# A change to a kernel

A Trainium2 kernel in raw Bass for eight cores. Each change is traced through the code before it is run; then its result is given, and at the end why.

## The inputs

From the reference program:

~~~python
D_MODEL = 1024
BATCH = 8
SEQ = 2048
DEPTH = 1
DEC_BATCH = 128
DEC_SEQ = 1
PAST_LEN = 16384
PAGE_SIZE = 128
D_MIX = D_MODEL
HEAD_DIM = 64
D_A = D_MIX // 2
D_B = D_MIX - D_A
N_GROUPS_A = D_A // HEAD_DIM
N_GROUPS_B = D_B // HEAD_DIM
K_A = 31
K_B = 3
D_FF = 2816
D_IN = 2 * D_A + 3 * D_B
LN_EPS = 1e-5
ALPHA = (2 * DEPTH) ** 0.25
BETA = (8 * DEPTH) ** -0.25
kernel_name = "hybrid_conformer_shortconv_decoder_step"
def setup_inputs(seed: int = 0) -> dict:
    key = jax.random.key(seed)
    ks = iter(jax.random.split(key, 32))
    f32 = jnp.float32
    def nrm(shape, scale):
        return jax.random.normal(next(ks), shape, f32) * scale
    def gain(shape):
        return 1.0 + nrm(shape, 0.02)
    L = DEPTH
    return {
        "x_prompt": nrm((BATCH, SEQ, D_MODEL), 1.0),
        "x_sample": nrm((DEC_BATCH, DEC_SEQ, D_MODEL), 1.0),
        "state_conv_a": nrm((L, DEC_BATCH, K_A - 1, D_A), 0.5),
        "state_conv_b": nrm((L, DEC_BATCH, K_B - 1, D_B), 0.5),
        "ln_f1_g": gain((L, D_MODEL)),
        "ln_f1_b": nrm((L, D_MODEL), 0.02),
        "f1_wg": nrm((L, D_MODEL, D_FF), D_MODEL ** -0.5),
        "f1_wu": nrm((L, D_MODEL, D_FF), D_MODEL ** -0.5),
        "f1_wd": nrm((L, D_FF, D_MODEL), BETA * D_FF ** -0.5),
        "w_in": nrm((L, D_MODEL, D_IN), D_MODEL ** -0.5),
        "b_in": nrm((L, D_IN), 0.02),
        "w_dw_a": nrm((L, K_A, D_A), K_A ** -0.5),
        "b_dw_a": nrm((L, D_A), 0.02),
        "ln_conv_g": gain((L, D_A)),
        "ln_conv_b": nrm((L, D_A), 0.02),
        "w_dw_b": nrm((L, K_B, D_B), K_B ** -0.5),
        "w_o": nrm((L, D_MIX, D_MODEL), BETA * D_MIX ** -0.5),
        "b_o": nrm((L, D_MODEL), 0.02),
        "ln_mix_g": gain((L, D_MODEL)),
        "ln_mix_b": nrm((L, D_MODEL), 0.02),
        "f2_wg": nrm((L, D_MODEL, D_FF), D_MODEL ** -0.5),
        "f2_wu": nrm((L, D_MODEL, D_FF), D_MODEL ** -0.5),
        "f2_wd": nrm((L, D_FF, D_MODEL), BETA * D_FF ** -0.5),
        "ln_f2_g": gain((L, D_MODEL)),
        "ln_f2_b": nrm((L, D_MODEL), 0.02),
    }
~~~

## The kernel

This version passes the check below. Parts that the changes do not touch are left out, as marked.

~~~python
import contextlib
import numpy as np
import concourse.bass as bass
import concourse.mybir as mybir
from concourse.bass_utils import run_bass_kernel_spmd
F32 = mybir.dt.float32
BF16 = mybir.dt.bfloat16
AF = mybir.ActivationFunctionType
ALU = mybir.AluOpType
AX = mybir.AxisListType
D = 1024
FF = 2816
# ... lines 13 to 17 left out
SEQ = 2048
NS = 16
KA = 31
KB = 3
NCORE = 8
BLK = 1024
# ... lines 24 to 26 left out
NWIN = 4
NXR = 5
NT = 17
NTOK = SEQ + NS
UW = 544
C_BIN = 0
C_WA = C_BIN + NIC
C_BA = C_WA + 4 * KA
C_LG = C_BA + 4
# ... lines 36 to 43 stand in the diff
    ENGS = ("pe", "act", "dve", "pool", "sp")
    def __init__(self, nc, stack):
        self.nc = nc
        self.stack = stack
        self.ops = []
        self.lastw = {}
        self.readers = {}
        self.dma_cnt = {}
        self.sems = {}
        self.eng_ops = {e: [] for e in self.ENGS}
# ... lines 54 to 57 left out
    def op(self, eng, fn, reads=(), writes=(), dma=None):
        o = _Op()
        o.eng = eng
        o.fn = fn
        o.inc = False
        o.waits = []
        o.count = 0
        oid = len(self.ops)
        deps = {}
        for r in reads:
            w = self.lastw.get(r)
            if w is not None:
                deps[w] = True
        for wt in writes:
            w = self.lastw.get(wt)
            if w is not None and w not in deps:
                deps[w] = False
            for rd in self.readers.get(wt, ()):
                if rd not in deps:
                    deps[rd] = False
        deps.pop(oid, None)
        o.deps = deps
        if dma is not None:
            self.dma_cnt[dma] = self.dma_cnt.get(dma, 0) + 16
            o.dma = (dma, self.dma_cnt[dma])
            self.sem(dma)
        else:
            o.dma = None
        for r in reads:
            self.readers.setdefault(r, []).append(oid)
        for wt in writes:
            self.lastw[wt] = oid
            self.readers[wt] = []
        o.idx = len(self.eng_ops[eng])
        self.eng_ops[eng].append(o)
        self.ops.append(o)
        return oid
    def finalize(self, final_wait_eng="sp"):
# ... lines 96 to 100 left out
        for o in self.ops:
# ... lines 102 to 120 left out
            for s, v in dma_w.items():
                seen_dma[e][s] = v
                o.waits.append(("dma", s, v))
            for f, idx in eng_w.items():
# ... lines 125 to 127 left out
                o.waits.append(("eng", f, prod))
# ... lines 129 to 137 left out
        def body_for(ename):
            def body(eng):
                for o in self.eng_ops[ename]:
# ... lines 141 to 145 left out
                    ins = o.fn(eng)
                    if o.dma is not None:
                        ins.then_inc(sems[o.dma[0]], 16)
                    elif o.inc:
                        ins.then_inc(esem[ename], 1)
# ... lines 151 to 160 left out
def build_nc():
    nc = bass.Bass("TRN2", target_bir_lowering=False)
    dt = nc.dram_tensor
    def din(name, shape):
        return dt(name, list(shape), F32, kind="ExternalInput").ap()
# ... lines 166 to 172 left out
    sca = din("sca", [NS * 30, DA])
    scb = din("scb", [NS * 2, DA])
    scat = din("scat", [128, 4 * NS * 30])
    scbt = din("scbt", [128, 4 * NS * 2])
    wgu = [din("wgu1", [NFC, 128, 2 * KC * 128]), din("wgu2", [NFC, 128, 2 * KC * 128])]
    wdd = [din("wd1", [FF, D]), din("wd2", [FF, D])]
    win = din("win", [NIC, 128, KC * 128])
    wod = din("wo", [D, D])
    lnbc = din("lnbc", [6, 128, D])
# ... lines 182 to 188 stand in the diff
    ys = dout("ys", [NS, D])
    nap = dout("nap", [128, 4, 30])
    nbp = dout("nbp", [128, 4, 2])
    nas = dout("nas", [NS * 29, DA])
    nasl = dout("nasl", [128, 4, NS])
    nbs = dout("nbs", [NS, DA])
    nbsl = dout("nbsl", [128, 4, NS])
    sca3 = sca.rearrange("(s j) c -> s j c", j=30)
    nas3 = nas.rearrange("(s j) c -> s j c", j=29)
    scb3 = scb.rearrange("(s j) c -> s j c", j=2)
    stack = contextlib.ExitStack()
    with stack:
        def sb(name, shape, dtype):
            return stack.enter_context(nc.sbuf_tensor("sb_" + name, list(shape), dtype))
        P = Prog(nc, stack)
# ... lines 204 to 210 stand in the diff
        xA = sb("xA", [128, 4, KC, 256], BF16)
        xB = sb("xB", [128, KC, NTOK - BLK], BF16)
        ring = sb("ring", [128, NSLOT, 2 * KC * 128], BF16)
        wring = sb("wring", [128, NWIN, KC * 128], BF16)
        wo = sb("wo", [128, KC, D], BF16)
        xr = sb("xr", [128, NXR, D], F32)
        xb = sb("xb", [128, 2, D], BF16)
        sg = sb("sg", [128, 2, 512], F32)
        stt = sb("stt", [128, 4, 2, 6], F32)
        mv = sb("mv", [128, 4, 4], F32)
        sttc = sb("sttc", [128, 4, 6], F32)
        mvc = sb("mvc", [128, 4, 4], F32)
        hbg = sb("hbg", [128, 4], F32)
        haloU = sb("haloU", [128, 4, 30], BF16)
# ... lines 225 to 227 left out
        accS = sb("accS", [128, 4, NS], F32)
# ... lines 229 to 236 left out
        WDC = 1024
        class Carve:
            def __init__(self, lo, hi):
                self.o, self.hi = lo, hi
# ... lines 241 to 245 left out
            def bf(self, n):
                a = RW[:, 2 * self.o:2 * self.o + n]
                self.o += (n + 1) // 2
                assert self.o <= self.hi, (self.o, self.hi)
                return a
        c0 = Carve(0, 5 * WDC)
        sgm = c0.f32(2 * 512).rearrange("p (s t) -> p s t", s=2)
# ... lines 253 to 259 stand in the diff
        accBS = c0.f32(4 * NS).rearrange("p (c t) -> p c t", c=4)
        c1 = Carve(5 * WDC, 11 * WDC)
        accA = c1.f32(8 * 512).rearrange("p (s c t) -> p s c t", s=2, c=4)
        catB = c1.bf(8 * 512).rearrange("p (s c t) -> p s c t", s=2, c=4)
        xnc = wring[:, 0:2, :].bitcast(F32)
        catA = wring[:, 2:4, :].rearrange("p s (c t) -> p (s c) t", c=2)
        WR = [("wring", i) for i in range(NWIN)]
        sgx = dgb[:, 0, 0:512].bitcast(F32)
# ... lines 268 to 272 left out
        ps = stack.enter_context(nc.psum_tensor("ps", [128, 8 * 512], F32))
        psb = ps[:].bitcast(BF16)
        def pst(b, n=1):
            return [("ps", b + i) for i in range(n)]
        def bank(b, n=512):
            return ps[:, b * 512:b * 512 + n]
        class Rot:
            def __init__(self, items):
                self.items, self.i = list(items), 0
            def __call__(self):
                v = self.items[self.i % len(self.items)]
# ... lines 284 to 290 stand in the diff
            ub.items, ub.i = list(items), 0
        sgr = Rot(range(2))
        sgmr = Rot(range(2))
        xrr = Rot(range(NXR))
        xbr = Rot(range(2))
        mvr = Rot(range(4))
        mvcr = Rot(range(4))
        dgr = Rot(range(2))
        def cc(col):
# ... lines 300 to 305 stand in the diff
            if tok0 >= BLK:
                return xB[:, k, tok0 - BLK:tok0 - BLK + n]
            (p, o) = divmod(tok0, 256)
            if o + n <= 256:
                return xA[:, p, k, o:o + n]
            assert o == 0 and n == 512
            return xA[:, p:p + 2, k, :]
        def xall(tok0, n):
            if tok0 >= BLK:
# ... lines 315 to 321 left out
        def fetch_wgu(i, parts=1):
            if i < len(wgu_seq):
# ... lines 324 to 326 left out
                for q in range(parts):
                    P.op("pool", lambda e, q=q: e.dma_start(out=ring[:, s, q * m:(q + 1) * m],
                                                            in_=wgu[w][f][:, q * m:(q + 1) * m], max_dma_last_dim=8192),
                         writes=[("ring", s, 0), ("ring", s, 1)] if parts == 1 else [("ring", s, q)],
                         dma="ring%d_%d" % (s, q))
# ... lines 332 to 358 left out
        def load_xr(t, src, rtok=()):
            rtok = list(rtok) + list(gate[0])
            s = xrr()
            n = tok(t)[1]
            P.op("sp", lambda e: e.dma_start(out=xr[:n, s, :], in_=src), reads=list(rtok), writes=[("xr", s)],
                 dma="xr_ld%d" % s)
            return s
# ... lines 366 to 373 left out
        def xpose_from(t, src, rtoks, bk):
            (tok0, n) = tok(t)
            def pe(e):
                for k in range(KC):
                    ins = e.transpose(out=psb[:, bk * 1024 + k * n: bk * 1024 + (k + 1) * n],
                                      in_=src[:n, k * 128:(k + 1) * 128], identity=ident_bf[:n, :n])
                return ins
# ... lines 381 to 393 left out
        def ln_head(t, s, bk, in_scale, eps, s2=None):
# ... lines 395 to 470 left out
        def store_xr(t, s, dst, wtok=()):
            n = tok(t)[1]
            P.op("sp", lambda e: e.dma_start(out=dst, in_=xr[:n, s, :]), reads=[("xr", s)], writes=list(wtok),
                 dma="xr_st%d" % s)
        def spill(which, t):
            (tok0, n) = tok(t)
            return xsp[which][tok0:tok0 + n, :]
# ... lines 478 to 525 left out
        def down(which, b, in_scale, eps, final, npar=0, aux=None):
            tl = [b * 8 + i for i in range(8)]
# ... lines 528 to 530 left out
            src = (lambda t: (x_src(t), ())) if which == 0 else (lambda t: (spill(1, t), [("x2", t)]))
            slots = {}
            pairs = {}
# ... lines 534 to 541 left out
            def mms(i, lo, hi, h_outer=False):
                t = tl[i]
                (tok0, n) = tok(t)
                l0 = tok0 - b * BLK
                yb = pairs[i]
                def pe(e, hs):
                    for f in range(lo, hi):
                        for h in hs:
                            ins = e.matmul(ps[:n, (yb + h) * 512:(yb + h + 1) * 512], lhsT=hT[:, f, l0:l0 + n],
                                           rhs=wd[:, f, h * 512:(h + 1) * 512], start=(f == 0), stop=(f == NFC - 1))
                    return ins
                def peq(e):
                    for f in range(lo, hi):
                        for j in range(4):
                            ins = e.matmul(ps[32 * j:32 * j + NS, yb * 512:yb * 512 + 256], lhsT=hT[:, f, l0:l0 + NS],
                                           rhs=wd[:, f, 256 * j:256 * j + 256], start=(f == 0), stop=(f == NFC - 1),
                                           tile_position=(0, 32 * j))
# ... lines 559 to 563 left out
                elif h_outer:
                    for a, n2, bk in ((0, 512, yb), (512, 256, yb + 1), (768, 256, 2)):
                        def pec(e, a=a, n2=n2, bk=bk):
                            for f in range(lo, hi):
                                ins = e.matmul(bank(bk, n2)[:n], lhsT=hT[:, f, l0:l0 + n],
# ... lines 569 to 577 left out
            for i, t in enumerate(tl):
# ... lines 579 to 585 left out
                    for c in range(0, NFC, 2):
                        mms(i, c, c + 2)
                else:
                    mms(i, 0, NFC, h_outer=(final and b == 1 and i == len(tl) - 1))
                while len(pend) > (1 if late is None else 0) and not final:
                    xpose(*pend.pop(0), tb())
# ... lines 592 to 598 stand in the diff
                def fin_tail(i, ctx):
                    t = tl[i]
                    if not final:
                        c = ln_tail2(ctx)
                        store_xr(t, slots[i], spill(0, t), [("x1", t)])
# ... lines 604 to 611 stand in the diff
                    pre(i + nsk)
                    continue
                if i == len(tl) - 1:
                    ctx = ln_head(t, slots[i], pairs[i], in_scale, eps)
                    return pend, lambda: pend.append(fin_tail(i, ctx))
                pend.append(fin(i))
                if late is not None:
                    pend.append(fin(*late))
                    late = None
                pre(i + nsk)
        def block_C(b):
            MC = ["RMC"]
            out = []
# ... lines 625 to 634 stand in the diff
            def proj(slot, tok0, n, bk):
                def pe(e):
                    for k in range(KC):
                        ins = e.matmul(bank(bk, n), lhsT=wring[:, slot, k * 128:(k + 1) * 128],
                                       rhs=xcol(k, tok0, n), start=(k == 0), stop=(k == KC - 1))
                    return ins
                P.op("pe", pe, reads=[("wring", slot)] + xtoks(tok0, n), writes=pst(bk))
            def tB(ch, p, sl):
                s1, s2 = sl
                P.op("dve", lambda e: e.tensor_copy(out=V[:, 0:2], in_=haloV[:, ch, :]),
                     reads=[("haloV", ch)] + MC, writes=["Vh"])
                for (tok0, n, pieces) in gs(p):
                    b1, b2, q = cb5(), cb5(), sgmr()
# ... lines 648 to 652 left out
                    for (lo, m, o) in pieces:
                        dst, wt = (VSb[:, ch, :], [("VS", ch)]) if o is None else (V[:, 2 + o:2 + o + m], halves("V", o, m))
# ... lines 655 to 668 left out
                if has_s(p):
                    cb3 = CB[:, ch, :].rearrange("p (s j) -> p s j", j=2)
                    P.op("dve", lambda e: e.tensor_scalar(out=accBS[:, ch, :], in0=cb3[:, :, 0], scalar1=cc(wb), scalar2=None,
                                                          op0=ALU.mult), reads=["CB", "cst"] + MC, writes=[("accBS", ch)])
                    P.op("dve", lambda e: e.scalar_tensor_tensor(
                        out=accBS[:, ch, :], in0=cb3[:, :, 1], scalar=cc(wb + 1), in1=accBS[:, ch, :],
                        op0=ALU.mult, op1=ALU.add), reads=["CB", "cst", ("accBS", ch)] + MC, writes=[("accBS", ch)])
                    P.op("dve", lambda e: e.scalar_tensor_tensor(
                        out=accBS[:, ch, :], in0=VSb[:, ch, :], scalar=cc(wb + 2), in1=accBS[:, ch, :],
# ... lines 678 to 686 stand in the diff
                    proj(s2, tok0, n, b2)
                    P.op("act", lambda e, n=n, b1=b1, q=q: e.activation(
                        out=sgm[:, q, :n], in_=bank(b1, n), func=AF.Tanh, scale=0.5, bias=hbg[:, ch:ch + 1]),
                        reads=pst(b1) + ["hbg"] + MC, writes=[("sgm", q)])
                    P.op("dve", lambda e, n=n, q=q: e.tensor_scalar(out=sgm[:, q, :n], in0=sgm[:, q, :n], scalar1=0.5,
# ... lines 692 to 751 stand in the diff
                        out=accS[:, ch, :], in0=USb[:, ch, :], scalar=cc(wa + 30), in1=redS[:, ch, :],
                        op0=ALU.mult, op1=ALU.add), reads=[("US", ch), ("redS", ch), "cst"] + MC, writes=[("accS", ch)])
                    P.op("dve", lambda e: e.tensor_scalar(out=accS[:, ch, :], in0=accS[:, ch, :], scalar1=cc(C_BA + ch),
                                                          scalar2=None, op0=ALU.add),
                         reads=[("accS", ch), "cst"], writes=[("accS", ch)])
            sl = {}
            def get(key, *fos):
                sl[key] = [next_win(fo) for fo in fos]
# ... lines 760 to 762 left out
            for ch in range(4):
# ... lines 764 to 777 left out
                def g0(ch=ch):
                    get("G", 8 + ch)
                    tG(ch, 0, sl["G"][0])
                def b1(ch=ch):
                    tB(ch, 1, sl["B"])
                    fw(2)
                    rep_in(ch, 1)
                def g1(ch=ch):
                    tG(ch, 1, sl["G"][0])
                    fw(1)
                out += [a0, a1]
# ... lines 789 to 795 stand in the diff
            b, par = u // 2, u % 2
# ... lines 797 to 821 stand in the diff
                                                      op0=ALU.add), reads=[("mvc", m)], writes=[("vec", m)])
                P.op("pool", lambda e: e.tensor_tensor(out=mvc[:n, m, 2:3], in0=mvc[:n, m, 3:4], in1=neghalf[:n, 0:1],
                                                       op=ALU.pow), reads=[("vec", m), "neghalf"], writes=[("rsc", m)])
# ... lines 825 to 838 stand in the diff
                def pe(e):
                    for ch in range(4):
                        ins = e.transpose(out=ps[:, bk * 512 + ch * n: bk * 512 + (ch + 1) * n],
                                          in_=xnc[:n, sl, ch * 128:(ch + 1) * 128], identity=ident[:n, :n])
                    return ins
                P.op("pe", pe, reads=[("xnc", sl), "ident"] + WR, writes=pst(bk))
                for ch in range(4):
                    dst = catA[:, ch, l0(t):l0(t) + n] if t < 16 else catS[:, ch, :]
                    wt = ("catA", ch, t % 4) if t < 16 else ("catS", ch)
# ... lines 848 to 851 left out
            def S3(t):
# ... lines 853 to 857 left out
                def peq(e):
                    for k in (4, 5, 6, 7, 0, 1, 2, 3):
                        for j in range(4):
                            ins = e.matmul(ps[32 * j:32 * j + NS, 4 * 512:4 * 512 + 256], lhsT=catS[:, k, :],
                                           rhs=wo[:, k, 256 * j:256 * j + 256], start=(k == 4), stop=(k == 3),
                                           tile_position=(0, 32 * j))
                    return ins
                def pe(e):
                    for k in (4, 5, 6, 7, 0, 1, 2, 3):
                        for h in range(2):
                            ins = e.matmul(ps[:n, (4 + h) * 512:(5 + h) * 512], lhsT=lhs(k),
                                           rhs=wo[:, k, h * 512:(h + 1) * 512], start=(k == 4), stop=(k == 3))
                    return ins
                rt = [("catS", k) for k in range(8)] if t == 16 else \
                    [("catA", k, t % 4) for k in range(4)] + [("catB", (par, k), h) for k in range(4) for h in range(2)]
# ... lines 873 to 884 stand in the diff
                    xbs[k] = cast_xb(tl[k], xslot[k])
# ... lines 886 to 892 stand in the diff
                        s2 = quarter_gather(4)
                        def late(k=k, s2=s2):
                            ctxs[k] = ln_head(tl[k], xslot[k], 4, ALPHA, EPS, s2)
                            finish(k)
                        left.append(late)
                        left.append(lambda k=k: xpose(tl[k], xbs[k], tb()))
                for k in at(i, 5, True):
                    xpose(tl[k], xbs[k], mb())
                for k in at(i, 4, True):
                    xbs[k] = cast_xb(tl[k], xslot[k])
                for k in at(i, 3, True):
                    finish(k)
                for k in at(i, 2, True):
                    ctxs[k] = ln_head(tl[k], xslot[k], 4, ALPHA, EPS)
# ... lines 907 to 913 stand in the diff
            P.op("pool", lambda e: e.dma_start(out=wo[:, 2 * q:2 * q + 2, :],
                                               in_=wod[256 * q:256 * q + 256, :].rearrange("(k p) d -> p k d", p=128)),
                 writes=[("wo", q)], dma="wo%d" % q)
        left = []
        def mixer(b, w, pend, lead, gC, gE):
# ... lines 919 to 927 left out
            if b == 1:
                def outs():
                    for src, dst, rt, key in ((haloV, nbp, "haloV", "st_nbp"), (VSb, nbsl, "VS", "st_nbs1"),
                                              (lastU, nap, "lastU", "st_nap"), (USb, nasl, "US", "st_nas1")):
                        P.op("sp", lambda e, src=src, dst=dst: e.dma_start(out=dst, in_=src[:, :, :]),
                             reads=[(rt, c) for c in range(4)] + ["RMC"], dma=key)
                side.append((outs, 0.0))
            e_a, e_b = unit_E(2 * b), unit_E(2 * b + 1)
            loads = [lambda i=i: load_wd(w, i) for i in range(11)]
# ... lines 937 to 944 stand in the diff
            else:
                side[-2] = (side[-2][0], 0.0)
            side.append((lambda: ([mode(k) for k in WR], mode("RMC"), banks(0, 1, 2)), 0.0))
            side.append((ea.pop(0)[1], gC))
            order = []
            while ea and ea[0][0] != "B5":
                order.append(("a",) + ea.pop(0))
# ... lines 952 to 984 left out
        def sample_state():
# ... lines 986 to 992 left out
            def chan(ch):
# ... lines 994 to 997 left out
                P.op("dve", lambda e: e.tensor_reduce(out=redS[:, ch, :], in_=prod.rearrange("p (s j) -> p s j", j=30),
                                                      axis=AX.X, op=ALU.add), reads=["prod"] + hrow(20), writes=[("redS", ch)])
            out.append(lambda: [chan(ch) for ch in range(4)])
            return out
        def fetch_xt(j):
            t0, n, src = (BLK + 512 * j, 512, xtb[j]) if j < 2 else (SEQ, NS, xts)
# ... lines 1004 to 1018 left out
        P.op("act", lambda e: e.activation(out=dummy[0:1, 4:5], in_=dummy[0:1, 5:6], func=AF.Silu), reads=["dummy_act"],
             writes=["dummy_act2"])
        P.op("dve", lambda e: e.memset(haloU[:], 0.0), writes=[("haloU", c) for c in range(4)])
        P.op("dve", lambda e: e.memset(haloV[:], 0.0), writes=[("haloV", c) for c in range(4)])
        P.op("dve", lambda e: e.memset(neghalf[:], -0.5), writes=["neghalf"])
        for m in RMS:
# ... lines 1025 to 1031 stand in the diff
        def consts2():
            P.op("dve", lambda e: e.tensor_copy(out=ident_bf[:], in_=ident[:]), reads=["ident"], writes=["ident_bf"])
            P.op("dve", lambda e: e.tensor_scalar(out=hbg[:, :], in0=cst[:, C_BIN + 4:C_BIN + 8], scalar1=0.5, scalar2=None,
                                                  op0=ALU.mult), reads=["cst"], writes=["hbg"])
            P.op("dve", lambda e: e.scalar_tensor_tensor(out=lnp[:, :], in0=lnp[:, :], scalar=1.0 / ALPHA, in1=lnb[:, 1, :],
                                                         op0=ALU.mult, op1=ALU.add),
                 reads=["lnp", ("lnb", 1)], writes=["lnp"])
        banks(0, 1, 2, 3, 4, 5, 6)
        def warm(n):
            def pe(e):
                for _ in range(n):
                    ins = e.matmul(bank(7), lhsT=dgb[:, 0, 0:128], rhs=dgb[:, 0, 128:640], start=True, stop=True)
                return ins
# ... lines 1045 to 1064 left out
        ev.sort(key=lambda v: v[0])
# ... lines 1066 to 1087 left out
def _prep_weights(inputs):
# ... lines 1089 to 1098 left out
    out["wo"] = np.ascontiguousarray(np.asarray(inputs["w_o"][0], f32))
    ln = [inputs[k][0] for k in ("ln_f1_g", "ln_f1_b", "ln_mix_g", "ln_mix_b", "ln_f2_g", "ln_f2_b")]
    out["lnbc"] = np.ascontiguousarray(np.broadcast_to(np.stack(ln).astype(f32)[:, None, :], (6, 128, D)))
    cst = np.zeros((128, NCST), f32)
    cst[:, C_BIN:C_BIN + NIC] = np.asarray(inputs["b_in"][0], f32).reshape(NIC, 128).T
    wa = np.asarray(inputs["w_dw_a"][0], f32)
    cst[:, C_WA:C_WA + 4 * KA] = wa.reshape(KA, 4, 128).transpose(2, 1, 0).reshape(128, 4 * KA)
    cst[:, C_BA:C_BA + 4] = np.asarray(inputs["b_dw_a"][0], f32).reshape(4, 128).T
    cst[:, C_LG:C_LG + 4] = np.asarray(inputs["ln_conv_g"][0], f32).reshape(4, 128).T
# ... lines 1108 to 1125 stand in the diff
def kernel(**inputs):
    f32 = np.float32
    if "nc" not in _NC_CACHE:
        _NC_CACHE["nc"] = build_nc()
    nc = _NC_CACHE["nc"]
    shared = _prep_weights(inputs)
    x_prompt = np.asarray(inputs["x_prompt"], f32)
    x_sample = np.asarray(inputs["x_sample"], f32)
# ... lines 1134 to 1164 left out
~~~

## The check

Each version is built for the chip and then run in the instruction-level simulator with its race detector on. The run must end, and the outputs must be finite and agree with the reference within bounds. A version can fail by a data race, a semaphore race, a deadlock, NaN or inf, wrong values, a read of memory that it has not written, or a refusal by the build. The simulator fills memory that was never written with NaN and refuses most reads of bytes that still belong to an earlier tile. The race detector takes semaphore waits and drains, with what follows from them, as order. Queue order serves between TensorE's matmuls and transposes, except in the row-tile case below; on another engine it does not order a compute instruction's write after an earlier compute instruction's read, whatever the distance. It also counts as data races, when nothing orders them, two engines on one PSUM bank and 32-partition quadrant, reads included; two matmuls from different row tiles of one tiling mode into one bank and quadrant; and two Pool instructions in which different Q7 cores both read or both write the same 16 partitions, the cores being counted from each operand's start partition. A wait on an engine's compute instruction covers its earlier compute instructions. Most reads of SBUF or PSUM bytes last written under another tensor's name are refused, padding included.

## Change 1, to the kernel above

~~~diff
--- before.py
+++ after.py
@@ -36,8 +36,9 @@
 C_LB = C_LG + 4
 C_WB = C_LB + 4
 C_WP = C_WB + 4 * KB
-NCST = C_WP + 128
-R2W = 540
+C_BP = C_WP + 256
+NCST = C_BP + 8
+R2W = 268
 class _Op:
     __slots__ = ("eng", "fn", "deps", "dma", "idx", "inc", "waits", "count")
 class Prog:
@@ -182,7 +183,7 @@
     cstd = din("cst", [128, NCST])
     bod = din("bo", [1, D])
     identd = din("ident", [128, 128])
-    estkd = din("estk", [128, 4, 32])
+    estkd = din("estk", [128, 16])
     uscr = nc.dram_tensor("uscr", [2, 128, UW], BF16).ap()
     xsp = [nc.dram_tensor("x1s", [NT * 128, D], F32).ap(), nc.dram_tensor("x2s", [NT * 128, D], F32).ap()]
     yp = dout("yp", [SEQ, D])
@@ -204,7 +205,7 @@
         ident = sb("ident", [128, 128], F32)
         ident_bf = sb("ident_bf", [128, 128], BF16)
         cst = sb("cst", [128, NCST], F32)
-        E4 = sb("E4", [128, 4, 32], F32)
+        E16 = sb("E16", [128, 16], F32)
         dgb = sb("dgb", [128, 1, 8 * 128], BF16)
         lnp = sb("lnp", [128, D], F32)
         lnb = sb("lnb", [128, 2, D], F32)
@@ -253,7 +254,7 @@
         V = c0.f32(514)
         accB = c0.f32(512)
         U = c0.bf(2 * UW).rearrange("p (s t) -> p s t", s=2)
-        R2 = c0.bf(8 * R2W).rearrange("p (s g t) -> p s g t", s=2, g=4)
+        R2 = c0.bf(16 * R2W).rearrange("p (s g t) -> p s g t", s=2, g=8)
         lastU = c0.f32(4 * 30).rearrange("p (c t) -> p c t", c=4)
         USb = c0.f32(4 * NS).rearrange("p (c t) -> p c t", c=4)
         VSb = c0.f32(4 * NS).rearrange("p (c t) -> p c t", c=4)
@@ -284,7 +285,18 @@
                 self.i += 1
                 return v
         ub = Rot((0, 1, 2, 3))
-        mb = Rot((3, 6, 7))
+        class Spare:
+            def __init__(self):
+                self.used, self.n = {3: 0, 6: 0, 7: 0}, 0
+            def mark(self, *bks):
+                self.n += 1
+                for k in bks:
+                    self.used[k] = self.n
+            def __call__(self):
+                k = min(self.used, key=lambda k: (self.used[k], k))
+                self.mark(k)
+                return k
+        mb = Spare()
         cb5 = Rot((4, 5, 6, 7))
         tb = Rot((0, 1))
         def banks(*items):
@@ -300,6 +312,13 @@
             return cst[:, col:col + 1]
         def tok(t):
             return (t * 128, 128) if t < 16 else (2048, NS)
+        def prow(ap, t):
+            if t == 16:
+                return ap[2048:2048 + NS, :]
+            j = t // 2
+            return ap[256 * j:256 * j + 256, :].rearrange("(r f) d -> f r d", f=2)[t % 2]
+        def two(ap):
+            return ap.rearrange("p (i f) -> p i f", f=2)
         def xtoks(tok0, n):
             return [("xT", t) for t in range(NT) if tok(t)[0] < tok0 + n and tok(t)[0] + tok(t)[1] > tok0]
         def xcol(k, tok0, n):
@@ -592,7 +611,7 @@
                 for h in aux.get(i, ()):
                     h()
                 if final and b == 1 and i == len(tl) - 1:
-                    ln_parts(slots[i], pairs[i], in_scale, eps, yp[t * 128:(t + 1) * 128, :])
+                    ln_parts(slots[i], pairs[i], in_scale, eps, prow(yp, t))
                     continue
                 def fin(i, s2=None):
                     return fin_tail(i, ln_head(tl[i], slots[i], pairs[i], in_scale, eps, s2))
@@ -604,8 +623,7 @@
                         return (t, c)
                     ln_tail(ctx)
                     if final:
-                        (tok0, n) = tok(t)
-                        store_xr(t, slots[i], yp[tok0:tok0 + n, :] if t < 16 else ys[:, :])
+                        store_xr(t, slots[i], prow(yp, t) if t < 16 else ys[:, :])
                         return None
                 if t == 16:
                     late = (i, quarter_gather(pairs[i]))
@@ -625,10 +643,10 @@
             def gs(p):
                 tok0 = (2 * b + p) * 512
                 if b == 1 and p == 1:
-                    return [(tok0, 264, ((0, 264, 0),)), (tok0 + 264, 264, ((0, 248, 264), (248, NS, None)))]
+                    return [(tok0, 256, ((0, 256, 0),)), (tok0 + 256, 272, ((0, 256, 256), (256, NS, None)))]
                 return [(tok0, 512, ((0, 512, 0),))]
             def halves(name, o, m, p=None):
-                return [(name, h) if p is None else (name, p, h) for h in range(2) if (o < 264 if h == 0 else o + m > 264)]
+                return [(name, h) if p is None else (name, p, h) for h in range(2) if (o < 256 if h == 0 else o + m > 256)]
             def ME(p):
                 return ["RM5", "RM6"][p]
             has_s = lambda p: b == 1 and p == 1
@@ -678,9 +696,10 @@
                         op0=ALU.mult, op1=ALU.add), reads=[("VS", ch), "cst", ("accBS", ch)] + MC, writes=[("accBS", ch)])
             def tA(ch, p, sl):
                 s1, s2 = sl
-                P.op("dve", lambda e: e.tensor_copy(out=U[:, p, 0:30], in_=haloU[:, ch, :]),
+                Ud = U[:, p, :].rearrange("c (f i) -> c i f", f=2)
+                P.op("dve", lambda e: e.tensor_copy(out=Ud[:, 0:15, :], in_=two(haloU[:, ch, :])),
                      reads=[("haloU", ch)] + MC, writes=[("Uh", p)])
-                P.op("dve", lambda e: e.memset(U[:, p, 542:UW], 0.0), reads=MC, writes=[("Uz", p)])
+                P.op("dve", lambda e: e.memset(Ud[:, 271:272, :], 0.0), reads=MC, writes=[("Uz", p)])
                 for (tok0, n, pieces) in gs(p):
                     b1, b2, q = cb5(), cb5(), sgmr()
                     proj(s1, tok0, n, b1)
@@ -692,60 +711,70 @@
                                                                     scalar2=0.5, op0=ALU.mult, op1=ALU.add),
                          reads=[("sgm", q)] + MC, writes=[("sgm", q)])
                     for (lo, m, o) in pieces:
-                        dst, wt = (USb[:, ch, :], [("US", ch)]) if o is None else (U[:, p, 30 + o:30 + o + m], halves("U", o, m, p))
+                        dst, wt = (two(USb[:, ch, :]), [("US", ch)]) if o is None else \
+                            (Ud[:, 15 + o // 2:15 + (o + m) // 2, :], halves("U", o, m, p))
                         P.op("dve", lambda e, lo=lo, m=m, b2=b2, q=q, dst=dst: e.scalar_tensor_tensor(
-                            out=dst, in0=ps[:, b2 * 512 + lo:b2 * 512 + lo + m], scalar=cc(C_BIN + ch),
-                            in1=sgm[:, q, lo:lo + m], op0=ALU.add, op1=ALU.mult),
+                            out=dst, in0=two(ps[:, b2 * 512 + lo:b2 * 512 + lo + m]), scalar=cc(C_BIN + ch),
+                            in1=two(sgm[:, q, lo:lo + m]), op0=ALU.add, op1=ALU.mult),
                             reads=pst(b2) + [("sgm", q), "cst"] + MC, writes=wt)
-                        if has_s(p) and o == 264:
+                        if has_s(p) and o == 256:
                             P.op("dve", lambda e, b2=b2, q=q: e.scalar_tensor_tensor(
-                                out=lastU[:, ch, :], in0=ps[:, b2 * 512 + 218:b2 * 512 + 248], scalar=cc(C_BIN + ch),
-                                in1=sgm[:, q, 218:248], op0=ALU.add, op1=ALU.mult),
+                                out=lastU[:, ch, :], in0=ps[:, b2 * 512 + 226:b2 * 512 + 256], scalar=cc(C_BIN + ch),
+                                in1=sgm[:, q, 226:256], op0=ALU.add, op1=ALU.mult),
                                 reads=pst(b2) + [("sgm", q), "cst"] + MC, writes=[("lastU", ch)])
-                P.op("dve", lambda e: e.tensor_copy(out=haloU[:, ch, :], in_=U[:, p, 512:542]),
+                P.op("dve", lambda e: e.tensor_copy(out=two(haloU[:, ch, :]), in_=Ud[:, 256:271, :]),
                      reads=[("U", p, 1)] + MC, writes=[("haloU", ch)])
                 P.op("sp", lambda e: e.dma_start(out=uscr[p], in_=U[:, p, :]),
                      reads=[("U", p, 0), ("U", p, 1), ("Uh", p), ("Uz", p)] + MC, writes=[("uscr", p)], dma="us_%d" % p)
             def rep_in(ch, p):
-                src = uscr[p].rearrange("(g c) t -> c g t", g=4)
-                for s_ in range(4):
-                    P.op("sp", lambda e, s_=s_: e.dma_start(out=R2[32 * s_:32 * s_ + 32, p, :, :], in_=src[:, :, s_:s_ + R2W]),
-                         reads=[("uscr", p)] + MC, writes=[("R2", p, s_)], dma="r2_%d_%d" % (p, s_))
+                src = uscr[p].rearrange("(g c) (f i) -> f c g i", g=8, f=2)
+                for o in range(8):
+                    P.op("sp", lambda e, o=o: e.dma_start(out=R2[16 * o:16 * o + 16, p, :, :],
+                                                          in_=src[o % 2][:, :, o // 2:o // 2 + R2W]),
+                         reads=[("uscr", p)] + MC, writes=[("R2", p, o)], dma="r2_%d_%d" % (p, o))
             def tG(ch, p, s1):
                 for (tok0, n, pieces) in gs(p):
                     bk = cb5()
                     proj(s1, tok0, n, bk)
                     for (lo, m, o) in pieces:
                         if o is not None:
-                            dst, wt = catB[:, p, ch, o:o + m], halves("catB", o, m, (p, ch))
-                            a, rt = accB[:, o:o + m], ["accB", "RM7"] + MC
+                            dst = catB[:, p, ch, :].rearrange("p (f i) -> p i f", f=2)[:, o // 2:(o + m) // 2, :]
+                            wt = halves("catB", o, m, (p, ch))
+                            a, rt = two(accB[:, o:o + m]), ["accB", "RM7"] + MC
+                            y = two(ps[:, bk * 512 + lo:bk * 512 + lo + m])
                         else:
                             dst, wt = catS[:, 4 + ch, :], [("catS", 4 + ch)]
                             a, rt = accBS[:, ch, :], [("accBS", ch)] + MC
-                        P.op("dve", lambda e, lo=lo, m=m, bk=bk, dst=dst, a=a: e.scalar_tensor_tensor(
-                            out=dst, in0=ps[:, bk * 512 + lo:bk * 512 + lo + m], scalar=cc(C_BIN + 8 + ch), in1=a,
+                            y = ps[:, bk * 512 + lo:bk * 512 + lo + m]
+                        P.op("dve", lambda e, dst=dst, a=a, y=y: e.scalar_tensor_tensor(
+                            out=dst, in0=y, scalar=cc(C_BIN + 8 + ch), in1=a,
                             op0=ALU.add, op1=ALU.mult),
                             reads=pst(bk) + ["cst"] + rt, writes=wt)
             def tD0(ch):
-                wcol = C_WP + ch * 32
+                wcol = C_WP + ch * 64
                 P.op("dve", lambda e: e.tensor_tensor(
-                    out=dgb[:, 0, :].rearrange("p (q g c) -> p q g c", q=8, g=4),
-                    in0=E4[:, :, :].unsqueeze(1).to_broadcast([128, 8, 4, 32]),
-                    in1=cst[:, wcol:wcol + 32].rearrange("p (q g) -> p q g", q=8).unsqueeze(3).to_broadcast([128, 8, 4, 32]),
-                    op=ALU.mult), reads=["E4", "cst"], writes=[("dgb", 0)])
+                    out=dgb[:, 0, :].rearrange("p (a c f) -> p a c f", a=32, f=2),
+                    in0=E16[:, :].unsqueeze(1).unsqueeze(3).to_broadcast([128, 32, 16, 2]),
+                    in1=cst[:, wcol:wcol + 64].rearrange("p (a f) -> p a f", a=32).unsqueeze(2).to_broadcast([128, 32, 16, 2]),
+                    op=ALU.mult), reads=["E16", "cst"], writes=[("dgb", 0)])
             def tD(ch, p):
                 bk = cb5()
                 def pe(e):
-                    for q in range(8):
-                        for g_ in range(4):
-                            ins = e.matmul(ps[32 * g_:32 * g_ + 32, bk * 512:(bk + 1) * 512],
-                                           lhsT=dgb[:, 0, q * 128 + 32 * g_: q * 128 + 32 * g_ + 32],
-                                           rhs=R2[:, p, g_, 4 * q: 4 * q + 512],
-                                           start=(q == 0), stop=(q == 7), tile_position=(0, 32 * g_))
+                    for hh in range(2):
+                        for q in range(4):
+                            for g_ in range(4):
+                                g = 4 * hh + g_
+                                ins = e.matmul(ps[32 * g_:32 * g_ + 32, bk * 512 + 256 * hh:bk * 512 + 256 * hh + 256],
+                                               lhsT=dgb[:, 0, (q * 8 + g) * 32:(q * 8 + g) * 32 + 32],
+                                               rhs=R2[:, p, g, 4 * q: 4 * q + 256],
+                                               start=(q == 0), stop=(q == 3), tile_position=(0, 32 * g_))
                     return ins
-                P.op("pe", pe, reads=[("dgb", 0)] + [("R2", p, s_) for s_ in range(4)] + MC, writes=pst(bk))
-                P.op("act", lambda e: e.activation(out=accA[:, p, ch, :], in_=bank(bk), func=AF.Identity, bias=cc(C_BA + ch)),
-                     reads=pst(bk) + ["cst", ME(p)], writes=[("accA", p, ch)])
+                P.op("pe", pe, reads=[("dgb", 0)] + [("R2", p, o) for o in range(8)] + MC, writes=pst(bk))
+                for hh in range(2):
+                    P.op("act", lambda e, hh=hh: e.activation(
+                        out=accA[:, p, ch, 256 * hh:256 * hh + 256], in_=ps[:, bk * 512 + 256 * hh:bk * 512 + 256 * hh + 256],
+                        func=AF.Identity, bias=cc(C_BP + 2 * ch + hh)),
+                        reads=pst(bk) + ["cst", ME(p)], writes=[("accA", p, ch, hh)])
                 if has_s(p):
                     wa = C_WA + ch * KA
                     P.op("dve", lambda e: e.scalar_tensor_tensor(
@@ -789,7 +818,10 @@
                 if ch:
                     out += [lambda ch=ch: [tD(ch - 1, p) for p in range(2)], lambda: None]
                 out += [b0, g0, b1, g1]
-            out.append(lambda: tD(3, 0))
+            def d30():
+                cb5.i += cb5.i % 2
+                tD(3, 0)
+            out.append(d30)
             out.append(lambda: tD(3, 1))
             return out
         def unit_E(u):
@@ -797,25 +829,10 @@
             tl = [u * 4 + i for i in range(4)] + ([16] if u == 3 else [])
             nt = len(tl)
             ME = ["RM5", "RM6"][par]
-            l0 = lambda t: (t - u * 4) * 128
+            l0 = lambda t: (2 * (t % 2) + t % 4 // 2) * 128
             xslot, ctxs, xbs, s1 = {}, {}, {}, {}
-            def S1(t):
-                n = tok(t)[1]
-                bk, m = mb(), mvcr()
-                if t < 16:
-                    srcs = [accA[:, par, ch, l0(t):l0(t) + 128] for ch in range(4)]
-                    rts = [("accA", par, ch) for ch in range(4)] + [ME]
-                else:
-                    srcs = [accS[:, ch, :] for ch in range(4)]
-                    rts = [("accS", ch) for ch in range(4)]
-                def pe(e):
-                    for ch in range(4):
-                        ins = e.transpose(out=ps[:n, bk * 512 + ch * 128: bk * 512 + (ch + 1) * 128], in_=srcs[ch],
-                                          identity=ident[:, :])
-                    return ins
-                P.op("pe", pe, reads=rts + ["ident"], writes=pst(bk))
-                pv = ps[:n, bk * 512:(bk + 1) * 512]
-                P.op("dve", lambda e: e.bn_stats(out=sttc[:n, m, :], in_=pv), reads=pst(bk), writes=[("sttc", m)])
+            def stats(n, pv, bks, m):
+                P.op("dve", lambda e: e.bn_stats(out=sttc[:n, m, :], in_=pv), reads=bks, writes=[("sttc", m)])
                 P.op("dve", lambda e: e.bn_aggr(out=mvc[:n, m, 0:2], in_=sttc[:n, m, :]),
                      reads=[("sttc", m)], writes=[("mvc", m)])
                 P.op("dve", lambda e: e.tensor_scalar(out=mvc[:n, m, 3:4], in0=mvc[:n, m, 1:2], scalar1=EPS, scalar2=None,
@@ -825,14 +842,38 @@
                 P.op("pool", lambda e: e.tensor_scalar(out=mvc[:n, m, 3:4], in0=mvc[:n, m, 0:1], scalar1=mvc[:n, m, 2:3],
                                                        scalar2=-1.0, op0=ALU.mult, op1=ALU.mult),
                      reads=[("mvc", m), ("rsc", m), ("vec", m)], writes=[("nmc", m)])
-                s1[t] = (bk, m)
+            def S1(t, pair=(6, 7)):
+                if t == 16:
+                    bk, bks = mb(), 1
+                    srcs = [accS[:, ch, :] for ch in range(4)]
+                    rts = [("accS", ch) for ch in range(4)]
+                else:
+                    bk, bks = pair[0], 2
+                    mb.mark(*[k for k in pair if k in mb.used])
+                    o = (t - u * 4) * 128 // 2
+                    srcs = [accA[:, par, ch, 256 * hh + o:256 * hh + o + 128] for ch in range(4) for hh in range(2)]
+                    rts = [("accA", par, ch, hh) for ch in range(4) for hh in range(2)] + [ME]
+                n = tok(t)[1]
+                def pe(e):
+                    for c, sv in enumerate(srcs):
+                        ins = e.transpose(out=ps[:n, bk * 512 + c * 128: bk * 512 + (c + 1) * 128], in_=sv, identity=ident[:, :])
+                    return ins
+                P.op("pe", pe, reads=rts + ["ident"], writes=pst(bk, bks))
+                if t == 16:
+                    m = mvcr()
+                    s1[t] = (ps[:n, bk * 512:(bk + 1) * 512], pst(bk), m)
+                    stats(n, *s1[t])
+                else:
+                    for f in range(2):
+                        pv = ps[:, bk * 512:(bk + 2) * 512].rearrange("p (c f) -> p f c", f=2)[:, f, :]
+                        s1[t + f] = (pv, pst(bk, 2), mvcr())
+                        stats(n, *s1[t + f])
             def S1b(t):
                 n = tok(t)[1]
-                (bk, m), sl = s1[t], t % 2
-                pv = ps[:n, bk * 512:(bk + 1) * 512]
+                (pv, bks, m), sl = s1[t], t % 2
                 P.op("act", lambda e: e.activation(out=xnc[:n, sl, :], in_=pv, func=AF.Identity,
                                                    scale=mvc[:n, m, 2:3], bias=mvc[:n, m, 3:4]),
-                     reads=pst(bk) + [("rsc", m), ("nmc", m)] + WR, writes=[("xnc", sl)])
+                     reads=bks + [("rsc", m), ("nmc", m)] + WR, writes=[("xnc", sl)])
             def S2(t):
                 n = tok(t)[1]
                 bk, sl = mb(), t % 2
@@ -873,12 +914,14 @@
                 P.op("pe", peq if t == 16 else pe, reads=rt + [("wo", q) for q in range(4)] + (["RM7"] + WR if t < 16 else []), writes=pst(4, 2))
             def at(i, d, prompt=False):
                 return [k for k in range(nt) if k + d == i and not (prompt and tl[k] == 16)]
-            def A(i):
+            def A(i, pair=(6, 7)):
                 for k in at(i, 1):
                     S2(tl[k])
                 for k in at(i, 0):
-                    S1(tl[k])
-                    xslot[k] = load_xr(tl[k], spill(0, tl[k]), [("x1", tl[k])])
+                    if tl[k] % 2 == 0:
+                        S1(tl[k], pair)
+                    x1t = [("x1", q) for q in ((tl[k] // 2 * 2, tl[k] // 2 * 2 + 1) if tl[k] < 16 else (16,))]
+                    xslot[k] = load_xr(tl[k], prow(xsp[0], tl[k]), x1t)
             def finish(k):
                 ln_tail(ctxs[k])
                 if tl[k] == 16:
@@ -886,7 +929,10 @@
                 store_xr(tl[k], xslot[k], spill(1, tl[k]), [("x2", tl[k])])
             def B(i):
                 for k in at(i, 0):
-                    S1b(tl[k])
+                    if tl[k] % 2 == 0:
+                        S1b(tl[k])
+                        if tl[k] < 16:
+                            S1b(tl[k] + 1)
                 for k in at(i, 2):
                     S3(tl[k])
                     if tl[k] == 16:
@@ -907,7 +953,7 @@
             out = []
             for i in range(9):
                 if i < nt + 1:
-                    out.append(("A%d" % i, lambda i=i: A(i)))
+                    out.append(("A%d" % i, lambda i=i, **kw: A(i, **kw)))
                 out.append(("B%d" % i, lambda i=i: B(i)))
             return out
         def load_wo(q):
@@ -937,8 +983,7 @@
             ea, eb = list(e_a), list(e_b)
             first = ea.pop(0)[1]
             def early():
-                mb.i = 2 if cb5.items[cb5.i % 4] == 6 else 1
-                first()
+                first(pair=(4, 5) if cb5.items[cb5.i % 4] == 7 else (6, 7))
             side.insert(len(side) - 1 - (1 if b == 1 else 0), (early, gC))
             if b == 0:
                 side[-1] = (side[-1][0], 0.0)
@@ -1025,7 +1070,7 @@
             mode(m)
         def consts():
             P.op("sp", lambda e: e.dma_start(out=cst[:], in_=cstd), reads=[("hT", 5, 1)], writes=["cst"], dma="c_cst")
-            P.op("sp", lambda e: e.dma_start(out=E4[:], in_=estkd), writes=["E4"], dma="c_e4")
+            P.op("sp", lambda e: e.dma_start(out=E16[:], in_=estkd), writes=["E16"], dma="c_e16")
             P.op("sp", lambda e: e.dma_start(out=ident[:], in_=identd), writes=["ident"], dma="c_ident")
             load_ln(0)
             P.op("sp", lambda e: e.dma_start(out=lnp[:, :], in_=bod.to_broadcast([128, D])), writes=["lnp"], dma="c_bo")
@@ -1108,18 +1153,19 @@
     cst[:, C_LB:C_LB + 4] = np.asarray(inputs["ln_conv_b"][0], f32).reshape(4, 128).T
     wb = np.asarray(inputs["w_dw_b"][0], f32)
     cst[:, C_WB:C_WB + 4 * KB] = wb.reshape(KB, 4, 128).transpose(2, 1, 0).reshape(128, 4 * KB)
-    wp = np.zeros((4, 32, 4, 8, 4), f32)
-    wa4 = wa.reshape(KA, 4, 4, 32)
-    for q in range(8):
-        for s_ in range(4):
-            j = 4 * q + s_
-            if j < KA:
-                wp[s_, :, :, q, :] = wa4[j].transpose(2, 0, 1)
-    cst[:, C_WP:C_WP + 128] = wp.reshape(128, 128)
+    wp = np.zeros((8, 16, 4, 4, 8, 2), f32)
+    wa5 = wa.reshape(KA, 4, 8, 16)
+    for q in range(4):
+        for o in range(8):
+            for f in range(2):
+                j = 8 * q + o - f
+                if 0 <= j < KA:
+                    wp[o, :, :, q, :, f] = wa5[j].transpose(2, 0, 1)
+    cst[:, C_WP:C_WP + 256] = wp.reshape(128, 256)
+    ba = np.asarray(inputs["b_dw_a"][0], f32).reshape(4, 2, 4, 16)
+    cst[:, C_BP:C_BP + 8] = np.repeat(ba.reshape(8, 64), 2, axis=1).T
     out["cst"] = cst
-    est = np.zeros((4, 32, 4, 32), f32)
-    est[:, np.arange(32), :, np.arange(32)] = 1.0
-    out["estk"] = np.ascontiguousarray(est.reshape(128, 4, 32))
+    out["estk"] = np.ascontiguousarray(np.tile(np.eye(16, dtype=f32), (8, 1)))
     out["bo"] = np.ascontiguousarray(np.asarray(inputs["b_o"], f32).reshape(1, D))
     out["ident"] = np.eye(128, dtype=f32)
     return out
~~~

### Trace

1. Hunks in order.
- `NCST` grows by 136 columns, `C_BP` is new, `R2W` = 268.
- `estk` and `E16` become [128, 16].
- `R2` becomes 2×8×268 bf16.
- `mb` becomes least-recently-used over banks 3, 6, 7.
- `prow` (parity rows) and `two` are new; `yp` stores use `prow`.
- `gs` and `halves` split at 256.
- `tA` writes `U` through `Ud`; `lastU` columns move.
- `rep_in`: 8 DMAs of 16 partitions.
- `tG` writes `catB` parity-major.
- `tD0` has new broadcasts; `tD` has two groups per bank and two evacuations.
- `d30` aligns `cb5.i`.
- `l0` changes, `stats` is split out, `S1` fills two banks and runs stats twice.
- `S1b`, `A` and `B` work in tile pairs; `xr` loads use `prow(xsp[0])`.
- `early` picks a bank pair.
- Host: `wp`, `ba`, `estk`.

2. Space in `c0` (5120 words). `sgm` 1024, `V` 514, `accB` 512, `U` 544, `R2` 16×268/2 = 2144, `lastU` 120, three of 64: total 5050, against 5066 with the old `R2` of 2160. `cst` gains 544 bytes per partition and `E4` to `E16` frees 448, a net 96 bytes. The SBUF total cannot be formed.

3. `U` layout. Position 2i+f lands at column 272f+i. The halo fills i = 0..14, data at o = 0, m = 512 fills i = 15..270, and the memset fills i = 271. For the split unit, o = 0 gives 15..142 and o = 256 gives 143..270. All 544 columns are written before the `uscr` DMA, which reads all four tokens. The halo copy `Ud[:, 256:271, :]` is positions 512..541 and reads `("U", p, 1)`; for o = 256, m = 256 `halves` gives h = 1. `lastU` columns 226..255 of the group at tok0+256 are tokens 482..511, the last 30. Each `scalar_tensor_tensor` has one PSUM tensor input.

4. `rep_in`. For o = 7, `src[1][:, :, 3:271]` stays inside 272. R2[16o+c, g, i] holds position 2i+o of channel 16g+c. Each DMA has its own semaphore `r2_p_o`, eight more in all, and `tD` reads all eight tokens. The last dim is contiguous, with 128 descriptors per DMA.

5. Convolution. `rhs` column i (from 4q) holds position 2i+8q+o. The output at partition 2c+f is token 2i+f and needs tap j = 8q+o−f, which is the host's `j`. Largest rhs column: 12+256 = 268 = `R2W`. Largest position: 2×267+7 = 541, which is written. Tap 30 with f = 1 is q = 3, o = 7 and is present. `dgb` index a×32+2c+f with a = q×8+g matches `lhsT` and the `wp` order (ch, q, g, f); `wcol` steps by 64. The `tD0` operands have partition plus three free dims.

6. Do the two groups in one bank clear each other? The Trainium skill, PSUM — Partial Sum Buffer, states that `first_mm` clears the bits, not the data, over the bank and quadrants written. `hh` is the outer loop, so group 0 ends at q = 3 before group 1 starts, and nothing accumulates onto group 0 afterwards. Both evacuations are on ACT after the whole `pe` op through `pst(bk)`. The bias for partition 32g_+2c+f is channel 128ch+64hh+16g_+c; `np.repeat(ba.reshape(8, 64), 2, axis=1).T` gives row r the entry r//2 = 16g_+c, column 2ch+hh.

7. `S1` values. o = 0 for the first pair and 128 for the second. Chunk c = 2ch+hh lands at columns 128c+2c'+f over two banks; each transpose output lies in one bank. `pv` for f strides by 2 over 512 channels in natural order. Row r of tile t+f is token 256j+2r+f, as in `prow`. `pv` crosses from bank `bk` to `bk+1`; the Trainium skill, Advanced Engine Details and Errata, says trn2 can read several banks with one instruction, and both reads carry `pst(bk, 2)`. All 1024 columns are written.

8. `l0` gives 0, 256, 128, 384 for the four tiles. `catB` column 256f+i for tile (j, f) is 256f+128j, equal to `l0`. `catA` is written and read by `l0` with token `t % 4`. The `lhs(k)` lines are left out. `S3` reads both `catB` halves. `xr` loads read both `x1` tokens of the pair. Later spills and `xT` keep the permuted tile index until `prow(yp, t)` undoes it; permutation stays within a 256-token piece.

9. Engines on a bank pair. `S1(t)` records DVE `bn_stats` twice on banks 6 and 7 and `S1b` records ACT reads of the same banks. The printed `op` makes no edge between two readers, so order comes only from tokens. Is each ACT read after both `bn_stats`?
- `S1b(t+1)` reads `rsc`/`nmc` of m+1, which follow `bn_stats(t+1)` and so cover `bn_stats(t)`.
- `S1b(t)` reads `bks`, `("rsc", m)`, `("nmc", m)` and `WR`. Its chain is `bn_stats(t)`, `bn_aggr`, `tensor_scalar`, two Pool ops. DVE order is stats(t) triple, then `bn_stats(t+1)`. The chain's last DVE instruction comes before `bn_stats(t+1)`, so the wait does not cover it.
- In the old code one `bn_stats` touched the bank and the chain closed it. The second reader is new.

10. Does another wait on ACT cover `bn_stats(t+1)`? An earlier ACT instruction, or `S1b(t)` itself, would have to wait, directly or through another engine, on `bn_stats(t+1)` or a later DVE instruction. Between `A(i)` and `B(i)` in one unit only `load_xr` is recorded, and `S1b` is first in `B`. `("xnc", sl)` waits on the PE transposes of an earlier `S2`, recorded before `S1`. For unit a's first pair, `early` runs `A0` well ahead, with `tD(3, 1)` and `mode` on `WR` in between; that may cover it. For i = 2, `A2` records `S2(t1)` then `S1(t2)`, and `B2` records `S1b(t2)` straight after. The interleave of the two units (lines 952 to 984) and the wait selection in `finalize` are left out. On the printed lines ACT's read of banks 6 and 7 in `S1b(t2)` and DVE's `bn_stats(t3)` have no order, on all four quadrants. The check counts that pair, reads included.

11. Bank reuse, briefly. For unit a, `S2` after `mb.mark(6, 7)` takes bank 3 first; `S2(t1)` in `A2` takes 6 after both `S1b` are recorded, and `S1` then waits on its readers through `writes=pst(bk, 2)`. Tokens do not protect a result overwritten before its read is recorded, so the other unit's `mb()` calls between `A` and `B` matter; those lie in the omitted interleave. `d30` makes `cb5.i` even, so `tD(3, 0)` takes 4 or 6, and `early` takes the pair away from the next bank: next 7 gives (4, 5), next 5 gives (6, 7). Pair (4, 5) is read in `B0`, before `S3` in `B2`. `mvcr` has four slots and a pair uses two.

12. Weighing. Layouts, indices, space and accumulation flags close. The open fault is step 10: `S1b(t)` on ACT and `bn_stats(t+1)` on DVE read one bank pair with no edge in the printed dependency code. A clobbered bank from step 11 is only possible and would show later, as wrong values. The forecast is a PSUM bank data race.

Verdict before the run: it fails with a data race (chance of passing: 36 in 100).

### Result

The version failed with a data race.

~~~text
PsumBankConflict: PSUM bank conflict (core 0): Activation READ(ps) and the earlier DVE READ(ps) both use PSUM bank 6, partitions 0-31, and nothing orders them: the earlier instruction is DVE instruction #282 and engine Activation is only synchronized with DVE instructions through #281.
Prior Instruction I-10117 : DVE BNStats out=[dt.float32@sb_sttc_set+18:[[24, 128], [1, 6]]] in=[dt.float32@ps_set+3073:[[4096, 128], [2, 512]]]  update:S[S_dve]++1
Current Instruction I-8580 : ACT Activation out=[dt.float32@sb_wring_set:[[2048, 128], [1, 512]]] in=[dt.float32@ps_set+3072:[[4096, 128], [2, 512]], dt.float32@sb_mvc_set+11:[[16, 128], [1, 1]], dt.float32@sb_mvc_set+10:[[16, 128], [1, 1]], 0] func=ActivationFunctionType.Identity  update:S[S_act]++1
~~~

## Trying a fix

Steps 9 and 10 found this. Activation reads from `ps` offset 3072 with `mvc` slot 2, synchronized through DVE #281; DVE #282, BNStats from offset 3073 into `sttc` slot 3, is the partner's. `S1b` must wait for both tiles' `sttc` tokens.

~~~diff
--- before.py
+++ after.py
@@ -874,5 +874,6 @@
                 P.op("act", lambda e: e.activation(out=xnc[:n, sl, :], in_=pv, func=AF.Identity,
                                                    scale=mvc[:n, m, 2:3], bias=mvc[:n, m, 3:4]),
-                     reads=bks + [("rsc", m), ("nmc", m)] + WR, writes=[("xnc", sl)])
+                     reads=bks + [("rsc", m), ("nmc", m)] + [("sttc", s1[q][2]) for q in (t, t ^ 1) if q in s1] + WR,
+                     writes=[("xnc", sl)])
             def S2(t):
                 n = tok(t)[1]
~~~

Each prompt tile's ACT read now depends on both `bn_stats` of its pair; tile 16 has no partner in `s1`. Dependencies still point backwards in recording order, so no cycle arises, and no memory or semaphore is added. The remaining risk is step 11: a bank rewritten by the other unit before `S1b` is recorded, or one of the four `mvcr` slots reused. The omitted interleave decides that; a pass is more likely than not. Chance of passing: 77 in 100.

The patched version passed the check.

The run confirms that the `sttc` reads order each ACT read after both `bn_stats` of its pair; the patched version was not run on a chip. The patch cures the fault. For the second tile the partner's token is redundant, since its own chain already follows both. The new `sttc` readers also make a later `bn_stats` on that slot wait for ACT. No part of the change is given up.

## Why change 1 failed

The deciding rule is that of the check and of the Trainium skill, PSUM — Partial Sum Buffer: two engines on one bank and quadrant collide, reads included. In the original kernel one `bn_stats` read the bank, and the `rsc`/`nmc` chain that ACT waits on followed it.

A chip would be harmed when the two reads overlap: that page reports `PSUM_COLLISION` and wrong data for readers (not run).

The trace in hindsight. Step 9 decided it. Step 10 rested on left-out lines, the interleave and `finalize`; the message settles that no other ACT wait covers #282. Which tile pair is reported stays unnamed, so `S1b(t2)` is only likely.

Step 8 rested on the omitted `lhs(k)`, step 11 on the omitted interleave, and step 2 could not form the SBUF total. The patched version keeps the layouts and bank choices and passes in the simulator, so the clobbered bank of step 11 does not show there.

To carry over. When a change adds a second VectorE read of a PSUM bank that ScalarE also reads, check that each ScalarE read is ordered, one way or the other, against every VectorE read of the same bank and quadrant. A wait on the statistics that ScalarE consumes covers only the VectorE instructions up to their producer. A dependency tracker that makes no edge between two readers does not supply that order.
